# A change to a kernel

A Trainium2 kernel in Tile. Each change is traced through the code before it is run; then its result is given, and at the end why.

## The inputs

From the reference program:

~~~python
D_MODEL = 1024
BATCH = 1
SEQ = 512
DEPTH = 1
DEC_BATCH = 1
DEC_SEQ = 1024
PAST_LEN = 128
D_FF = 2816
MIX_WIDTH = D_MODEL
RG_WIDTH = D_MODEL // 4
RG_HEADS = 4
RG_BW = RG_WIDTH // RG_HEADS
RG_C = 8.0
CONV_W = 4
CONV_LEFT = 2
ATT_HEADS = 4
HEAD_DIM = D_MODEL // 16
ATT_WIDTH = ATT_HEADS * 2 * HEAD_DIM
F_WIDTH = MIX_WIDTH - RG_WIDTH - ATT_WIDTH
F_GROUPS = 4
F_GW = F_WIDTH // F_GROUPS
Q_BLOCK = 128
SPLITS = [RG_WIDTH, 2 * RG_WIDTH, 2 * RG_WIDTH + ATT_WIDTH, 2 * RG_WIDTH + 2 * ATT_WIDTH, 2 * RG_WIDTH + 3 * ATT_WIDTH]
V_OFF = 2 * RG_WIDTH + 2 * ATT_WIDTH
IN_WIDTH = 2 * RG_WIDTH + 3 * ATT_WIDTH + F_WIDTH
ALPHA = (2.0 * DEPTH) ** 0.25
BETA = (8.0 * DEPTH) ** -0.25
LN_EPS = 1e-5
NORM_EPS = 1e-5
kernel_name = 'hymba_rglru_diffattn_fnet_macaron_encoder'
~~~

The reference program's inputs, by name, type and shape:

~~~text
x_prompt: float32 [1, 512, 1024]
x_sample: float32 [1, 1024, 1024]
ln_g: float32 [1, 3, 1024]
ln_b: float32 [1, 3, 1024]
ffn1_wg: float32 [1, 1024, 2816]
ffn1_wu: float32 [1, 1024, 2816]
ffn1_wd: float32 [1, 2816, 1024]
ffn2_wg: float32 [1, 1024, 2816]
ffn2_wu: float32 [1, 1024, 2816]
ffn2_wd: float32 [1, 2816, 1024]
w_in: float32 [1, 1024, 2304]
conv_w: float32 [1, 4, 256]
conv_b: float32 [1, 256]
rg_wa: float32 [1, 2, 4, 64, 64]
rg_ba: float32 [1, 2, 256]
rg_wx: float32 [1, 2, 4, 64, 64]
rg_bx: float32 [1, 2, 256]
rg_lambda: float32 [1, 2, 256]
lambda_qk: float32 [1, 4, 64]
subln_g: float32 [1, 128]
w_out: float32 [1, 1024, 1024]
~~~

## The kernel

This version passes the check below. Parts that the changes do not touch are left out, as marked.

~~~python
# ... lines 1 to 6 stand in the diff
import concourse.tile as tile
from concourse import mybir
from concourse.bass_utils import run_bass_kernel_spmd
from concourse.masks import make_identity
dt = mybir.dt
F32, F32R, F16, BF16 = dt.float32, dt.float32r, dt.float16, dt.bfloat16
# ... lines 13 to 15 left out
DRAM = bass.MemoryType.DRAM
P = 128
D = 1024
KD = D // P
FF = 2816
CH = 512
SEQS = (512, 1024)
RG, HEADS, HD = 256, 4, 64
ATT = HEADS * 2 * HD
# ... lines 25 to 28 left out
OFF_Q, OFF_K, OFF_V, OFF_F = 2 * RG, 2 * RG + ATT, 2 * RG + 2 * ATT, 2 * RG + 3 * ATT
PASSES = ((0, 0), (0, 1), (1, 0))
DIST0 = 896
NCH, TPC = 3, CH // P
QC = 256
EARLY, LATE = 3, 2
# ... lines 35 to 41 left out
BATCH = 4
POOLED = lambda t: t % 2 == 0
# ... lines 44 to 52 stand in the diff
HALF = ROWS // 2
HT = HALF // 2 * P
UNITS = 5
# ... lines 56 to 63 stand in the diff
def run(steps):
    for _ in steps:
        pass
class Steps:
    def __init__(self, *parts):
        self.parts, self.done = chain(*parts), 0
# ... lines 70 to 74 left out
def along(steps, others, share):
    for n, _ in enumerate(steps):
        while others.done < int(share(n)):
            next(others, None)
    run(others)
class Kernel:
# ... lines 81 to 86 stand in the diff
        return self.ps.tile([P] + shape, F32, tag=tag, name=tag, bufs=self.banks[tag])
    @contextmanager
# ... lines 89 to 95 stand in the diff
    def split(self, hi, lo, src):
        self.nc.scalar.copy(hi, src)
        self.nc.vector.tensor_sub(lo, src, f32(hi))
    def mm3(self, out, lhs, rhs, first, last, onto=False):
        for n, (l, r) in enumerate(PASSES):
# ... lines 101 to 107 stand in the diff
        return w
    def transposed(self, xt, col, x):
        ps = self.psum("big", [KD, P])
# ... lines 111 to 139 stand in the diff
            ts = range(t0, min(t0 + BATCH, part.stop))
            n = len(ts)
# ... lines 142 to 148 left out
            for t in ts:
                k = t - t0
                nc.scalar.activation(self.slot("b", [D], BF16), rows[t], AF.Square, bias=mean[:, k:k + 1],
                                     accum_out=var[:, k:k + 1])
            nc.vector.tensor_scalar(var, var, 1.0 / D, EPS / ALPHA ** 2, op0=ALU.mult, op1=ALU.add)
# ... lines 154 to 218 stand in the diff
        sums = self.consts.tile([P, 2, HALF, 1], F32, name=f"sums{n}")
        def load(p):
            ws = []
            for w in (wg, wu):
                raw = self.slot("w", [KD, PAIR])
                nc.sync.dma_start(raw, w[:, p * PAIR:(p + 1) * PAIR].rearrange("(k p) f -> p k f", p=P))
                ws.append(raw)
            return ws
        def load_down(p):
# ... lines 228 to 236 stand in the diff
        class Weights:
            def __init__(s, raw):
                s.a11, s.a21 = raw[:, :h, :P], raw[:, :h, P:]
                s.a12, s.a22 = raw[:, h:, :P], raw[:, h:, P:]
            def made(s, k):
                if k == 0:
                    x = s.a12
                elif k == 1:
                    x = s.a11
                elif k == 2:
                    x = s.s1 = self.slot("b", [h, P])
                    nc.vector.tensor_add(x, s.a21, s.a22)
                elif k == 3:
                    x = s.s2 = self.slot("b", [h, P])
                    nc.vector.tensor_sub(x, s.s1, s.a11)
                elif k == 4:
                    x = s.s1
                    nc.vector.tensor_sub(x, s.a12, s.s2)
                elif k == 5:
                    x = s.s2
                    nc.vector.tensor_sub(x, s.a11, s.a21)
                else:
                    x = s.a22
                w = self.slot("a", [2, h, P], F32R)
                self.split(w[:, 0], w[:, 1], x)
                return w
        def quarter():
            return self.slot("t", [HT])
        def product(ps, w, k, onto=False):
# ... lines 266 to 299 stand in the diff
                nc.scalar.activation(g, x, AF.Silu)
                got[i, j] = g
# ... lines 302 to 307 left out
        def down(got, ws, t, last):
            j, sl = t // 3, slice(t % 3 * P, (t % 3 + 1) * P)
            pd = self.psum("big", [D])
            for dh in range(2):
                cols = slice(dh * CH, (dh + 1) * CH)
                for i in range(2):
                    self.mm3(pd[:, cols], lambda l: got[i, j][:, l, sl], lambda r: ws[i][:, r, cols], i == 0, i == 1)
            acc = {"accum_out": sums[:, half, t, :]} if last else {}
            nc.vector.scalar_tensor_tensor(accs[t], pd, 0.5 / ALPHA, accs[t], op0=ALU.mult, op1=ALU.add, **acc)
        def norm(half, accs, parts):
            params = self.ln_params(which)
# ... lines 319 to 326 stand in the diff
                    w, k = todo.pop(0)
# ... lines 328 to 384 stand in the diff
        w_in = self.ins["w_in"][0]
        def block(off, out):
            made = []
            def prepare():
                made.append(self.weights(w_in[:, off:off + P].rearrange("(k p) f -> p k f", p=P)))
            def chunk(c):
                xt, w = xts[c](), made[0]
                ps = self.psum("big", [CH])
                for k in range(KD):
                    self.mm3(ps, lambda l: w[:, l, k, :], lambda r: xt[r][:, k, :], k == 0, k == KD - 1)
                q, c0 = CHUNKS[c]
                out(q, slice(c0, c0 + CH), ps)
            return prepare, chunk
        def plain(name, j):
            def out(q, sl, ps):
                e = self.slot("b", [CH])
                nc.scalar.copy(e, ps)
                nc.sync.dma_start(self.scr[name, q][j, :, sl], e)
            return out
        def queries_or_keys(h, j):
            sc = HD ** -0.5 * 2.0 ** (2 * (h + 1))
            def out(q, sl, ps):
                e = [self.slot("b", [CH], F32R) for _ in range(2)]
                if j == 0:
                    nc.scalar.mul(e[0], ps, sc)
                    nc.vector.scalar_tensor_tensor(e[1], ps, sc, f32(e[0]), op0=ALU.mult, op1=ALU.subtract)
                else:
                    self.split(e[0], e[1], ps)
# ... lines 413 to 416 left out
        def values(j):
# ... lines 418 to 421 left out
            def chunk(c):
                xt = xts[c]()
                q, c0 = CHUNKS[c]
                for t in range(TPC):
                    ps = self.psum("big", [2 * P])
                    for k in range(KD):
                        self.mm3(ps, lambda l: xt[l][:, k, t * P:(t + 1) * P], lambda r: made[k // 4][:, r, k % 4, :],
                                 k == 0, k == KD - 1)
                    e = self.slot("b", [2 * P])
                    nc.scalar.copy(e, ps)
                    nc.sync.dma_start(self.scr["v", q][c0 // P + t, :, j * 2 * P:(j + 1) * 2 * P], e)
            return prepare, chunk
        blocks = [block(o + j * P, plain(n, j)) for n, o in (("rx", 0), ("rg", RG)) for j in range(2)]
        blocks += [block(OFF_F + j * P, plain("f", j)) for j in range(2)]
        blocks += [values(j) for j in range(2)]
# ... lines 437 to 442 stand in the diff
                if n == EARLY - 1 and c + 1 < NCH:
                    xts[c + 1]()
                chunk(c)
                yield
        for prepare, chunk in blocks[EARLY:-LATE]:
# ... lines 448 to 451 left out
        for prepare, _ in blocks[-LATE:]:
# ... lines 453 to 457 left out
    def rglru_consts(self):
        nc, ins, c = self.nc, self.ins, self.consts
# ... lines 460 to 471 left out
        l4, z, e, s2, poly = v[:, 5], v[:, 0], v[:, 1], v[:, 2], v[:, 3]
# ... lines 473 to 487 left out
        for j in range(2):
# ... lines 489 to 495 stand in the diff
            for hf in range(2):
# ... lines 497 to 500 left out
        return gw
    def rglru(self, q, S, gw):
# ... lines 503 to 518 stand in the diff
            hs = []
# ... lines 520 to 526 stand in the diff
                        nc.scalar.activation(o[:, c * CH:(c + 1) * CH], ps, AF.Sigmoid, bias=self.ba[:, d, g, cb:cb + 1])
# ... lines 528 to 534 stand in the diff
                nc.vector.scalar_tensor_tensor(m, m, 1.0, r, op0=ALU.add, op1=ALU.mult)
# ... lines 536 to 540 left out
                else:
                    nc.vector.tensor_tensor_scan(m[:, ::-1], a[:, ::-1], i[:, ::-1], 0.0, op0=ALU.mult, op1=ALU.add)
# ... lines 543 to 555 stand in the diff
            yield
    def attention_consts(self):
        nc, c = self.nc, self.consts
        lq = self.slot("b", [4, HD])
        nc.sync.dma_start(lq.rearrange("p a b -> p (a b)"),
                          self.ins["lambda_qk"][0].rearrange("a b -> (a b)")[None, :].to_broadcast([P, 4 * HD]))
        nc.vector.tensor_mul(lq[:, 0::2, :], lq[:, 0::2, :], lq[:, 1::2, :])
        self.lam = c.tile([P, 4], F32, name="lam")
# ... lines 564 to 568 left out
        nc.sync.dma_start(self.subg, self.ins["subln_g"][0][:, None])
# ... lines 570 to 576 stand in the diff
    def attention(self, blocks, dist, others):
        nc = self.nc
        JQ = QC // P
        def ready(q, h):
            if q == 1 and h > 0:
                return (1, KD - 1, 0) in self.mixed
            return len(self.projected) >= (2 * NCH * (h + 1) if q == 0 and h < HEADS - 1 else 2 * NCH * (HEADS - 1) + 2)
        def load(q, h):
            while not ready(q, h):
                next(others)
            S = SEQS[q]
            if S > CH:
# ... lines 589 to 595 stand in the diff
                nc.sync.dma_start(f32(qs[s]), f32(self.scr["qk", q, h, 0])[i].rearrange("(c p) s -> p c s", p=HD))
                yield
                for hl in range(2):
                    nc.sync.dma_start(f32(kd[s, hl]), f32(self.scr["qk", q, h, 1])[hl].rearrange("(c p) s -> p c s", p=HD))
                    yield
            nc.sync.dma_start(vv, self.scr["v", q][:, :, h * P:(h + 1) * P].rearrange("t p e -> p t e"))
        packs, chunks, pairs = {}, {}, []
        def scores(q, h, qb):
            S = SEQS[q]
# ... lines 605 to 607 left out
            if j == 0:
                zz = self.tiny("zz", [JQ, 2])
# ... lines 610 to 618 stand in the diff
            for c in range(2):
                ps = self.psum("big", [S]) if S > CH else both[:, c]
# ... lines 621 to 631 left out
        def weigh(q, h, qb, sb, mx):
            NB, j = SEQS[q] // P, qb % JQ
            chunk = chunks[q, h, qb // JQ]
# ... lines 635 to 641 stand in the diff
                    chunk[1] = pairs[0][:, qb // JQ % 2]
            wt = chunk[1]
# ... lines 644 to 651 left out
        def values(q, h, qc):
            NB = SEQS[q] // P
            zz, wt = chunks.pop((q, h, qc))
            vv = packs[q, h][2]
            po = self.psum("mm", [QC])
            for kb in range(NB):
                nc.tensor.matmul(po, vv[:, kb, :], wt[:, kb, :], start=kb == 0, stop=kb == NB - 1)
            o = self.slot("b", [2, QC])
            o, sq = o[:, 0], o[:, 1]
            nc.scalar.copy(o, po)
            nc.scalar.square(sq, po)
            ms = self.tiny("ms", [2, JQ])
            nc.vector.scalar_tensor_tensor(ms[:, 0], zz[:, :, 0], EPS, zz[:, :, 0], op0=ALU.mult, op1=ALU.mult)
# ... lines 665 to 670 left out
            yield
            pb = self.psum("mm", [QC])
            for j in range(JQ):
                nc.tensor.transpose(pb[:, j * P:(j + 1) * P], ms[:, 1, j:j + 1].to_broadcast([P, P]), self.ident)
            nc.vector.scalar_tensor_tensor(o, o, self.subg, pb, op0=ALU.mult, op1=ALU.mult)
            y = self.slot("b", [2, QC], F32R)
            self.split(y[:, 0], y[:, 1], o)
            nc.sync.dma_start(f32(self.scr["y", q, 2 + h])[:, :, qc * QC:(qc + 1) * QC].rearrange("a p s -> p a s"), f32(y))
            self.mixed[q, 2 + h, qc * QC] = 1
        heads = list(dict.fromkeys((q, h) for q, h, _ in blocks))
        loads = [load(*head) for head in heads]
# ... lines 682 to 700 left out
        for tail in tails:
            run(tail)
# ... lines 703 to 712 stand in the diff
            pieces = [(0, fp)]
            if H > N:
# ... lines 715 to 721 stand in the diff
            return fs
# ... lines 723 to 730 left out
        for cb in range(2):
# ... lines 732 to 734 left out
            for t in range(0, S // P, 2):
                ps = self.psum("big", [2, 2 * P])
                for i in range(2):
# ... lines 738 to 744 stand in the diff
        def table():
            if order:
# ... lines 747 to 749 left out
        for tiles, sl, mirror in parts:
# ... lines 751 to 755 left out
            for t in tiles:
                table()
                tab = tabs.pop(0)
                for cs in range(2):
                    for cb in range(2):
                        self.mm3(pss[cb][:, cs if mirror else 0], lambda l: abs_[cb][l][:, t, cs * P:(cs + 1) * P],
                                 lambda r: tab[:, cs, r], t == tiles[0] and cs == 0 and (mirror or cb == 0),
                                 t == tiles[-1] and cs == 1 and (mirror or cb == 1))
            for cb in range(2):
                if mirror:
                    c = self.slot("b", [2, N])
                    nc.scalar.copy(c[:, 1], pss[cb][:, 0])
                    nc.vector.tensor_add(c[:, 0], c[:, 1], pss[cb][:, 1])
                    nc.vector.tensor_sub(c[:, 1], c[:, 1], pss[cb][:, 1])
                    for i, to in enumerate((sl, mirror)):
                        self.split(ys[cb][0][:, to], ys[cb][1][:, to], c[:, i])
# ... lines 772 to 779 left out
    def out_proj(self, c, src, accs, beside=None):
        nc = self.nc
        w_out = self.ins["w_out"][0]
        q, c0 = CHUNKS[c]
        if beside:
# ... lines 785 to 792 stand in the diff
        for e in (0, 1, 6, 7, 2, 3, 4, 5):
            parts = range(c0, c0 + CH, QC) if 2 <= e < 6 else (c0,)
            while not all((q, e, s) in self.mixed for s in parts):
                yield
            nc.sync.dma_start(f32(yt[e]), f32(self.scr["y", q, e])[:, :, c0:c0 + CH].rearrange("a p s -> p a s"))
# ... lines 798 to 804 stand in the diff
            for t in range(TPC):
                ps = self.psum("mm", [2 * P])
                for e in range(KD):
                    self.mm3(ps, lambda l: yt[e][:, l, t * P:(t + 1) * P], lambda r: ws[e // 4][:, r, e % 4, :], e == 0, e == KD - 1)
                if beside:
                    x = self.slot("b", [2 * P])
                    nc.sync.dma_start(x, src[t][:, sl])
                else:
                    x = accs[t][:, sl]
                nc.vector.scalar_tensor_tensor(x, ps, 1.0 / ALPHA, x, op0=ALU.mult, op1=ALU.add,
                                               accum_out=self.sums[:, c, t, dq:dq + 1])
# ... lines 816 to 818 left out
    def run(self):
        tc, nc, ins = self.tc, self.nc, self.ins
        with ExitStack() as ctx:
            self.consts = c = ctx.enter_context(tc.tile_pool(name="consts", bufs=1))
            self.small = ctx.enter_context(tc.tile_pool(name="small", bufs=4))
            dram = ctx.enter_context(tc.tile_pool(name="dram", bufs=1, space=DRAM))
            self.shared = ctx.enter_context(tc.tile_pool(name="shared", bufs=1))
            self.ident = c.tile([P, P], F32, name="ident")
            make_identity(nc, self.ident)
            self.mhalf = c.tile([P, 4], F32, name="mhalf")
            nc.vector.memset(self.mhalf, -0.5)
            self.ones = c.tile([P, 1], F32, name="ones")
            nc.vector.memset(self.ones, 1.0)
            self.sums = c.tile([P, NCH, TPC, 4], F32, name="sums")
# ... lines 833 to 850 left out
            def tables():
                yield
                pieces = [(self.scr["chan", q].rearrange("a p n -> p a n"), ins["chan"][q].rearrange("a p n -> p a n"))
                          for q in range(2)]
                pieces += [(self.scr["dft", q][t, :, cs], ins[f"dft{q}"][t, :, cs])
                           for q in range(2) for t in range(ins[f"dft{q}"].shape[0]) for cs in range(2)]
                for n, (to, table) in enumerate(pieces):
                    b = self.slot("b", [2, FN], F32R)
                    nc.gpsimd.dma_start(b, table)
# ... lines 860 to 902 stand in the diff
    return b.astype(np.uint32).view(np.float32)
# ... lines 904 to 915 left out
    for q, S in enumerate(SEQS):
        t = []
        for tiles, sl, _ in fourier_parts(S):
# ... lines 919 to 933 left out
    arrays, ins = {}, {}
# ... lines 935 to 937 left out
        ins[name] = nc.dram_tensor(f"in_{name}", a.shape, dt.from_np(a.dtype), kind="ExternalInput").ap()
    outs = [nc.dram_tensor(f"out_{i}", (1, S, D), F32, kind="ExternalOutput").ap() for i, S in enumerate(SEQS)]
# ... lines 940 to 943 left out
~~~

## The check

Each version is built for the chip and then run in the instruction-level simulator with its race detector on. The run must end, and the outputs must be finite and agree with the reference within bounds. A version can fail by a data race, a semaphore race, a deadlock, NaN or inf, wrong values, a read of memory that it has not written, or a refusal by the build. The simulator fills memory that was never written with NaN and refuses most reads of bytes that still belong to an earlier tile. Tile gives a tile its slot at its first write; tiles of one tag take their slots in the order in which the code first writes them, while other ready work may be reordered; a deadlock over slots is found when the kernel is built. The race detector takes semaphore waits and drains, with what follows from them, as order. Queue order serves between TensorE's matmuls and transposes, except in the row-tile case below; on another engine it does not order a compute instruction's write after an earlier compute instruction's read, whatever the distance. It also counts as data races, when nothing orders them, two engines on one PSUM bank and 32-partition quadrant, reads included; two matmuls from different row tiles of one tiling mode into one bank and quadrant; and two Pool instructions in which different Q7 cores both read or both write the same 16 partitions, the cores being counted from each operand's start partition. A wait on an engine's compute instruction covers its earlier compute instructions. Most reads of SBUF or PSUM bytes last written under another tensor's name are refused, padding included.

## Change 1, to the kernel above

~~~diff
--- before.py
+++ after.py
@@ -1,6 +1,6 @@
 import math
 from contextlib import ExitStack, contextmanager
-from itertools import chain, islice
+from itertools import chain, cycle, islice
 import numpy as np
 import concourse.bacc as bacc
 import concourse.bass as bass
@@ -44,9 +44,10 @@
 MIXER = lambda nc, q, qb: nc.vector
 LOOK = (2, 3)
 CHUNKS = ((0, 0), (1, 0), (1, CH))
-SLOTS = {"xt": 6, "w": 5}
-MIXER_SLOTS = {"a": 14, "r": 2, "b": 3}
-FFN_SLOTS = {"a": 12, "b": 3, "t": 8, "h": 5}
+SLOTS = {"xt": 6, "w": 5, "x": 6, "p": 2, "a": 5, "b": 3}
+TURNS, TURNS_LATE = "axaxapaxaxapx", "apaxaapax"
+MIXER_SLOTS = {"r": 2, "m": 4}
+FFN_SLOTS = {"t": 7, "h": 5}
 MIXER_BANKS = {"big": 3, "mm": 2}
 FFN_BANKS = {"up": 4, "big": 2}
 ROWS = sum(SEQS) // P
@@ -56,8 +57,9 @@
 PAIR = 2 * P
 NP = FF // PAIR
 SEVEN = range(7)
+STAGE = 2
 PREP = 3
-SCRATCH = 4096
+SCRATCH = 2048
 SQ_SCALE = 2.0 ** 64
 def f32(ap):
     return ap.bitcast(F32)
@@ -81,6 +83,8 @@
     def __init__(self, tc, ins, outs):
         self.tc, self.nc, self.ins, self.outs = tc, tc.nc, ins, outs
     def slot(self, tag, shape, dtype=F32):
+        if tag == "any":
+            tag = next(self.turns)
         pool, bufs = (self.shared, SLOTS) if tag in SLOTS else (self.pool, self.slots)
         return pool.tile([P] + shape, dtype, tag=tag, name=tag, bufs=bufs[tag])
     def psum(self, tag, shape):
@@ -89,7 +93,7 @@
     def phase(self, name, slots, banks):
         with self.tc.tile_pool(name=name, bufs=1, reuse_waits="tile") as self.pool, \
                 self.tc.tile_pool(name=f"{name}_ps", bufs=1, space=PSUM, reuse_waits="tile") as self.ps:
-            self.slots, self.banks = slots, banks
+            self.slots, self.banks, self.raw = slots, banks, "r" if "r" in slots else "a"
             yield
     def tiny(self, tag, shape):
         return self.small.tile([P] + shape, F32, tag=tag, name=tag)
@@ -101,7 +105,7 @@
             self.nc.tensor.matmul(out, lhs(l), rhs(r), start=first and n == 0, stop=last and n == 2, skip_group_check=onto)
     def weights(self, src):
         _, a, b = src.shape
-        raw = self.slot("r", [a, b])
+        raw = self.slot(self.raw, [a, b])
         self.nc.sync.dma_start(raw, src)
         w = self.slot("w", [2, a, b], F32R)
         self.split(w[:, 0], w[:, 1], raw)
@@ -111,29 +115,45 @@
         for k in range(KD):
             self.nc.tensor.transpose(ps[:, k, :], x[:, k * P:(k + 1) * P], self.ident)
         self.split(xt[0][:, :, col:col + P], xt[1][:, :, col:col + P], ps)
-    def load_rows(self, src):
+    def load_rows(self, src, tag):
         xs = []
         for row in src:
-            x = self.slot("a", [D])
+            x = self.slot(tag, [D])
             self.nc.sync.dma_start(x, row)
             xs.append(x)
         return xs
-    def columns(self, rows, ready=lambda: None, after=lambda: None):
+    def columns(self, rows):
         made = []
         def get():
             if not made:
-                ready()
                 made.append([self.slot("xt", [KD, CH], F32R) for _ in range(2)])
                 for t, x in enumerate(rows()):
                     self.transposed(made[0], t * P, x)
-                after()
+            return made[0]
+        return get
+    def columns_to(self, rows, to):
+        for t, row in enumerate(rows):
+            x, = self.load_rows([row], "p")
+            yield
+            xt = [self.slot("a", [KD, P], F32R) for _ in range(2)]
+            self.transposed(xt, 0, x)
+            for l in range(2):
+                self.nc.sync.dma_start(f32(to[l])[:, :, t * P:(t + 1) * P], f32(xt[l]))
+            yield
+    def columns_from(self, src):
+        made = []
+        def get():
+            if not made:
+                made.append([self.slot("xt", [KD, CH], F32R) for _ in range(2)])
+                for x, l in zip(made[0], src):
+                    self.nc.sync.dma_start(f32(x), f32(l))
             return made[0]
         return get
     def ln_params(self, i):
-        p = self.slot("w", [2, D])
-        for j, n in enumerate(("ln_g", "ln_b")):
-            self.nc.sync.dma_start(p[:, j, :], self.ins[n][0][i:i + 1, :].to_broadcast([P, D]))
-        return p
+        ps = [self.slot("p", [D]) for _ in range(2)]
+        for p, n in zip(ps, ("ln_g", "ln_b")):
+            self.nc.sync.dma_start(p, self.ins[n][0][i:i + 1, :].to_broadcast([P, D]))
+        return ps
     def layer_norm(self, rows, sums, params, dst=None, part=range(TPC)):
         nc = self.nc
         for t0 in part[::BATCH]:
@@ -154,65 +174,75 @@
             nc.gpsimd.tensor_tensor(rs, var, self.mhalf[:, :n], op=ALU.pow)
             for t in ts:
                 a, k = rows[t], t - t0
-                nc.vector.scalar_tensor_tensor(a, a, mean[:, k:k + 1], params[:, 0, :], op0=ALU.add, op1=ALU.mult)
+                nc.vector.scalar_tensor_tensor(a, a, mean[:, k:k + 1], params[0], op0=ALU.add, op1=ALU.mult)
             for t in ts:
                 a, k = rows[t], t - t0
                 if POOLED(t):
                     nc.scalar.activation(a, a, AF.Identity, scale=rs[:, k:k + 1])
-                    nc.gpsimd.tensor_add(a, a, params[:, 1, :])
+                    nc.gpsimd.tensor_add(a, a, params[1])
                 else:
-                    nc.vector.scalar_tensor_tensor(a, a, rs[:, k:k + 1], params[:, 1, :], op0=ALU.mult, op1=ALU.add)
+                    nc.vector.scalar_tensor_tensor(a, a, rs[:, k:k + 1], params[1], op0=ALU.mult, op1=ALU.add)
                 if dst is not None:
                     STORE(nc, t).dma_start(dst[t], a)
-    def turned(self, rows):
-        fs = []
-        for x in rows:
-            ps = self.psum("big", [KD, P])
-            for k in range(KD):
-                self.nc.tensor.transpose(ps[:, k, :], x[:, k * P:(k + 1) * P], self.ident)
-            f = self.slot("a", [KD, P])
-            self.nc.scalar.copy(f, ps)
-            fs.append(f)
-        return fs
-    def seven(self, turned):
+    def seven(self, rows, store, order, add):
         nc = self.nc
+        h = KD // 2
+        for n, r in order:
+            x, y = rows(r)
+            xa, xb, ya, yb = x[:, :CH], x[:, CH:], y[:, :CH], y[:, CH:]
+            if n == 2:
+                add.tensor_tensor(xa, ya, xa, op=ALU.subtract)
+            elif n == 3:
+                add.tensor_tensor(xa, yb, xa, op=ALU.subtract)
+            elif n == 5:
+                add.tensor_tensor(ya, yb, ya, op=ALU.subtract)
+            elif n == 6:
+                add.tensor_tensor(xb, xb, xa, op=ALU.subtract)
+            v = (xb, xa, xa, xa, yb, ya, xb)[n]
+            ps = self.psum("big", [KD, P])[:, :h]
+            for k in range(h):
+                nc.tensor.transpose(ps[:, k, :], v[:, k * P:(k + 1) * P], self.ident)
+            store(n, r, ps)
+            yield
+    def operands(self):
         xt = [self.slot("xt", [UNITS, 2, HT], F32R) for _ in range(6)]
         h = KD // 2
-        def store(n, r, x):
+        def pieces(n):
             done = 0
             while done < h:
                 u = n * h + done
                 m = min(h - done, UNITS - u % UNITS)
-                to = xt[u // UNITS][:, u % UNITS:u % UNITS + m, :, r * P:(r + 1) * P]
-                self.split(to[:, :, 0], to[:, :, 1], x[:, done:done + m])
+                yield done, done + m, xt[u // UNITS][:, u % UNITS:u % UNITS + m]
                 done += m
+        def store(n, r, ps):
+            for k0, k1, to in pieces(n):
+                to = to[:, :, :, r * P:(r + 1) * P]
+                self.split(to[:, :, 0], to[:, :, 1], ps[:, k0:k1])
         def operand(n, k):
             u = n * h + k
             return xt[u // UNITS][:, u % UNITS]
-        def steps():
-            t1s, t2s = [], []
-            for n in SEVEN:
-                for r, (f, g) in enumerate(turned):
-                    b11, b21, b12, b22 = f[:, :h], f[:, h:], g[:, :h], g[:, h:]
-                    if n in (0, 1, 4):
-                        store(n, r, (b21, b11, None, None, b22)[n])
-                        continue
-                    if n == 2:
-                        nc.vector.tensor_sub(b11, b12, b11)
-                        x = b11
-                    elif n == 3:
-                        nc.vector.tensor_sub(b11, b22, b11)
-                        x = b11
-                    elif n == 5:
-                        nc.vector.tensor_sub(b12, b22, b12)
-                        x = b12
-                    else:
-                        nc.vector.tensor_sub(b21, b21, b11)
-                        x = b21
-                    store(n, r, x)
-                yield
-        return operand, steps()
-    def ffn(self, n, which, src, dst, first=None, beside=iter(()), meanwhile=iter(())):
+        return pieces, store, operand
+    def operands_to(self, rows, scr, order):
+        def store(n, r, ps):
+            e = self.slot("a", [KD // 2, 2, P], F32R)
+            self.split(e[:, :, 0], e[:, :, 1], ps)
+            self.nc.sync.dma_start(f32(scr[n])[:, :, :, r * P:(r + 1) * P], f32(e))
+        return self.seven(rows, store, order, self.nc.vector)
+    def operands_from(self, scr):
+        pieces, _, operand = self.operands()
+        for n in SEVEN:
+            for k0, k1, to in pieces(n):
+                self.nc.sync.dma_start(f32(to), f32(scr[n])[:, k0:k1])
+        return operand
+    def pairs(self, src):
+        held = {}
+        def get(r):
+            if r not in held:
+                held.clear()
+                held[r] = self.load_rows([src[r], src[r + HALF // 2]], "p")
+            return held[r]
+        return get
+    def ffn(self, n, which, src, dst, scr, first=False, beside=iter(()), staged=iter(()), meanwhile=iter(())):
         nc = self.nc
         h = KD // 2
         wg, wu, wd = (self.ins[f"ffn{n}_{w}"][0] for w in ("wg", "wu", "wd"))
@@ -228,9 +258,9 @@
             out = []
             for i in range(2):
                 f0 = p * PAIR + i * P
-                raw = self.slot("a", [D])
+                w = self.slot("w", [2, D], F32R)
+                raw = f32(w[:, 1])
                 nc.sync.dma_start(raw, wd[f0:f0 + P, :])
-                w = self.slot("w", [2, D], F32R)
                 self.split(w[:, 0], w[:, 1], raw)
                 out.append(w)
             return out
@@ -266,34 +296,41 @@
             for c in range(h):
                 x = operand(k, c)
                 self.mm3(ps, lambda l: w[:, l, c, :], lambda r: x[:, r], not onto and c == 0, c == h - 1, onto)
-        def up(p, m, w, got, between):
+        def up(m, w, got, between):
             b = self.psum("up", [CH])[:, :HT]
             product(b, w(), 0)
+            yield
             a = self.psum("up", [CH])[:, :HT]
             product(a, w(), 1)
             s = quarter()
             nc.scalar.copy(s, a)
             nc.vector.tensor_add(s, s, b)
             out(m, got, 0, 0, s)
+            yield
             c = self.psum("up", [CH])[:, :HT]
             product(c, w(), 2)
             p5 = quarter()
             nc.scalar.copy(p5, c)
             between()
+            yield
             product(a, w(), 3, True)
             s = quarter()
             nc.scalar.copy(s, a)
+            yield
             product(c, w(), 4, True)
             nc.vector.tensor_add(s, s, c)
             out(m, got, 0, 1, s)
             between()
+            yield
             product(a, w(), 5, True)
             nc.scalar.copy(s2 := quarter(), a)
             nc.vector.tensor_add(s2, s2, p5)
             out(m, got, 1, 1, s2)
             between()
+            yield
             product(a, w(), 6, True)
             out(m, got, 1, 0, a)
+            yield
         def out(m, got, i, j, x):
             if m == 0:
                 g = x if (i, j) != (1, 0) else quarter()
@@ -319,8 +356,7 @@
             for part in parts:
                 self.layer_norm(accs, sums[:, half], params, dst[half * HALF:(half + 1) * HALF], part)
                 yield
-        def prepared(ws):
-            todo = [(w, k) for w in ws for k in SEVEN]
+        def prepared(todo):
             made = []
             def get():
                 while todo and len(made) <= PREP:
@@ -328,57 +364,67 @@
                     made.append(w.made(k))
                 return made.pop(0)
             return get
+        ready = iter(())
         if first:
-            operand = first
-            accs = self.load_rows(src[:HALF])
+            rows = self.load_rows(src[:HALF], "x")
+            raws = load(0)
+            _, store, operand = self.operands()
+            ready = self.seven(lambda r: rows[r::3], store, [(k, r) for k in SEVEN for r in range(3)], nc.gpsimd)
+            run(islice(ready, 6))
         else:
             raws = load(0)
-            accs = self.load_rows(src[:HALF])
-            operand, steps = self.seven([self.turned(accs[r::3]) for r in range(3)])
-            run(steps)
-        norms = iter(())
+            operand = self.operands_from(scr[0])
+        staging = self.operands_to(self.pairs(src[HALF:]), scr[1], [(k, r) for r in range(3) for k in SEVEN])
+        norms = accs = None
         for half in range(2):
-            if first or half:
-                raws = load(0)
             tiles = []
             for p in range(NP):
-                w = prepared([Weights(r) for r in raws])
                 got = {}
+                left = [Weights(r) for r in raws]
                 def between():
                     if tiles:
                         tiles.pop(0)()
-                    else:
+                    elif norms:
                         next(norms, None)
-                up(p, 0, w, got, between)
-                if p + 1 < NP:
-                    raws = load(p + 1)
-                if half and p == 0:
-                    run(norms)
-                    accs = self.load_rows(src[HALF:])
-                ws = load_down(p)
-                up(p, 1, w, got, between)
-                while tiles:
-                    between()
-                next(beside, None)
-                tiles = [lambda got=got, ws=ws, t=t, last=p == NP - 1: down(got, ws, t, last) for t in range(HALF)]
-            if half == 0:
-                fs = [self.turned(self.load_rows(src[HALF:][r::3])) for r in range(3)]
-                operand, steps = self.seven(fs)
-                next(steps)
-                next(steps)
-                for _ in steps:
-                    if tiles:
-                        tiles.pop(0)()
+                    if STAGE <= p:
+                        next(staging, None)
+                if p:
+                    w = prepared([(x, k) for x in left for k in SEVEN])
+                    products = chain(*(up(m, w, got, between) for m in range(2)))
+                else:
+                    w = prepared([(x, k) for k in SEVEN for x in left])
+                    products = chain(*zip(up(0, w, got, between), up(1, w, got, between)))
+                for i, _ in enumerate(products):
+                    if not p and i % 2:
+                        run(islice(ready, 3))
+                    if i == len(SEVEN) - 1:
+                        if p + 1 < NP:
+                            raws = load(p + 1)
+                        ws = load_down(p)
                 while tiles:
                     tiles.pop(0)()
+                if p == 0:
+                    if norms:
+                        run(norms)
+                    accs = self.load_rows(src[half * HALF:(half + 1) * HALF], "x")
+                next(beside, None)
+                order = range(HALF) if p < NP - 1 else (3, 0, 1, 2, 4, 5)
+                tiles = [lambda got=got, ws=ws, t=t, last=p == NP - 1: down(got, ws, t, last) for t in order]
+            run(staging)
+            if half == 0:
+                raws = load(0)
+                operand = self.operands_from(scr[1])
+                for tile in tiles:
+                    tile()
                 norms = norm(0, accs, [range(0, 3), range(3, 6)])
+                staging = staged
             else:
                 run(beside)
-                params = norm(1, accs, [range(t, t + 1) for t in range(HALF)])
+                norms = norm(1, accs, [range(t, t + 1) for t in order])
                 for tile in tiles:
                     next(meanwhile, None)
                     tile()
-                    next(params)
+                    next(norms)
                 run(meanwhile)
     def project(self, xts):
         nc = self.nc
@@ -437,6 +483,7 @@
         blocks += [block(o + h * P, queries_or_keys(h, j)) for h in range(HEADS) for j, o in enumerate((OFF_Q, OFF_K))]
         for prepare, _ in blocks[:EARLY]:
             prepare()
+            yield
         for c in range(NCH):
             xts[c]()
             for n, (_, chunk) in enumerate(blocks[:EARLY]):
@@ -489,7 +536,7 @@
             nc.vector.tensor_scalar(self.cl[:, j].rearrange("p a b -> p (a b)"), z, (-8.0, 8.0)[j], None, op0=ALU.mult)
     def rglru_gates(self):
         nc = self.nc
-        gw = [self.slot("a", [2, 2, 2, P], F32R) for _ in range(2)]
+        gw = [self.slot("m", [2, 2, 2, P], F32R) for _ in range(2)]
         raw = self.slot("r", [2, 2, 2, P])
         nc.vector.memset(raw, 0.0)
         for g, n in enumerate(("rg_wa", "rg_wx")):
@@ -503,16 +550,16 @@
         nc = self.nc
         nch = S // CH
         for cb in range(2):
-            rx = self.slot("a", [S])
+            rx = self.slot("any", [S])
             nc.sync.dma_start(rx, self.scr["rx", q][cb])
-            xc = self.slot("a", [S])
+            xc = self.slot("any", [S])
             nc.vector.tensor_scalar(xc, rx, self.cw[:, 2, cb:cb + 1], self.cb[:, cb:cb + 1], op0=ALU.mult, op1=ALU.add)
             for j, o in ((0, -2), (1, -1), (3, 1)):
                 d, s = slice(max(0, -o), S - max(0, o)), slice(max(0, o), S + min(0, o))
                 nc.vector.scalar_tensor_tensor(xc[:, d], rx[:, s], self.cw[:, j, cb:cb + 1], xc[:, d], op0=ALU.mult, op1=ALU.add)
             xs = []
             for c in range(nch):
-                x = self.slot("a", [2, CH], F32R)
+                x = self.slot("any", [2, CH], F32R)
                 self.split(x[:, 0], x[:, 1], xc[:, c * CH:(c + 1) * CH])
                 xs.append(x)
             yield
@@ -520,7 +567,7 @@
             for d in range(2):
                 gates = []
                 for g in range(2):
-                    o = self.slot("a", [S])
+                    o = self.slot("any", [S])
                     for c in range(nch):
                         ps = self.psum("mm", [CH])
                         self.mm3(ps, lambda l: gw[l][:, d, g, cb, :], lambda r: xs[c][:, r], True, True)
@@ -528,7 +575,7 @@
                     gates.append(o)
                     yield
                 r, i = gates
-                a, m = self.slot("a", [S]), self.slot("a", [S])
+                a, m = self.slot("any", [S]), self.slot("any", [S])
                 nc.scalar.activation(a, r, AF.Exp, scale=self.cl[:, 0, d, cb:cb + 1])
                 nc.scalar.activation(r, r, AF.Tanh, scale=self.cl[:, 1, d, cb:cb + 1])
                 nc.vector.tensor_mul(m, a, a)
@@ -543,13 +590,13 @@
                 hs.append(m)
                 yield
             nc.vector.tensor_add(hs[0], hs[0], hs[1])
-            g = self.slot("a", [S])
+            g = self.slot("any", [S])
             nc.sync.dma_start(g, self.scr["rg", q][cb])
             nc.scalar.activation(g, g, AF.Gelu_apprx_tanh)
             nc.vector.tensor_mul(g, g, hs[0])
             for c in range(nch):
                 sl = slice(c * CH, (c + 1) * CH)
-                y = self.slot("a", [2, CH], F32R)
+                y = self.slot("any", [2, CH], F32R)
                 self.split(y[:, 0], y[:, 1], g[:, sl])
                 nc.sync.dma_start(f32(self.scr["y", q, cb])[:, :, sl].rearrange("a p s -> p a s"), f32(y))
                 self.mixed[q, cb, c * CH] = 1
@@ -570,7 +617,7 @@
         nc.vector.tensor_scalar(self.subg, self.subg, 1.0 - LAM_INIT, None, op0=ALU.mult)
     def distances(self):
         nc = self.nc
-        t, d = (self.slot("a", [DIST0 + SEQS[1]], F16) for _ in range(2))
+        t, d = (self.slot("m", [DIST0 + SEQS[1]], F16) for _ in range(2))
         nc.gpsimd.iota(t, pattern=[[-1, DIST0 + SEQS[1]]], base=DIST0, channel_multiplier=1, allow_small_or_imprecise_dtypes=True)
         nc.vector.scalar_tensor_tensor(d, t, -1.0, t, op0=ALU.mult, op1=ALU.min)
         return d
@@ -589,7 +636,7 @@
                 qv, kd = self.slot("xt", [4, S], F32R), self.slot("xt", [2, 2, S], F32R)
                 qs, vv = qv[:, 0:2], f32(qv[:, 2]).rearrange("p (b e) -> p b e", e=P)
             else:
-                qs, kd, vv = self.slot("a", [2, S], F32R), self.slot("w", [2, 2, S], F32R), self.slot("a", [S // P, P])
+                qs, kd, vv = self.slot("any", [2, S], F32R), self.slot("w", [2, 2, S], F32R), self.slot("any", [S // P, P])
             packs[q, h] = qs, kd, vv
             for i in range(2):
                 s = slice(i * HD, (i + 1) * HD)
@@ -610,9 +657,9 @@
                 chunks[q, h, qb // JQ] = [zz, None]
             zz = chunks[q, h, qb // JQ][0]
             if S > CH:
-                sb = [self.slot("a", [S]) for _ in range(2)]
+                sb = [self.slot("any", [S]) for _ in range(2)]
             else:
-                sb = self.slot("a", [2, S])
+                sb = self.slot("any", [2, S])
                 sb = [sb[:, c] for c in range(2)]
                 both = self.psum("big", [2, S])
             mx = self.tiny("mx", [4])
@@ -635,7 +682,7 @@
             zz = chunk[0]
             if j == 0:
                 if NB * QC == D:
-                    chunk[1] = self.slot("a", [NB, QC])
+                    chunk[1] = self.slot("any", [NB, QC])
                 else:
                     if qb % (2 * JQ) == 0:
                         pairs[:] = [self.slot("xt", [2, NB, QC])]
@@ -703,10 +750,10 @@
     def fnet(self, q, S):
         nc = self.nc
         H, N = S // 2, FN
-        ct = self.slot("a", [2, 2 * P], F32R)
+        ct = self.slot("any", [2, 2 * P], F32R)
         nc.sync.dma_start(f32(ct), f32(self.scr["chan", q]).rearrange("a p n -> p a n"))
         def folded(cb):
-            f, fp = self.slot("a", [S]), self.slot("a", [S])
+            f, fp = self.slot("any", [S]), self.slot("any", [S])
             nc.sync.dma_start(f, self.scr["f", q][cb])
             nc.vector.tensor_add(fp[:, :H], f[:, :H], f[:, H:])
             nc.vector.tensor_sub(fp[:, H:], f[:, :H], f[:, H:])
@@ -715,7 +762,7 @@
                 nc.vector.tensor_add(f[:, :N], fp[:, :N], fp[:, N:H])
                 nc.vector.tensor_sub(fp[:, N:H], fp[:, :N], fp[:, N:H])
                 pieces = [(0, f[:, :N]), (N, fp[:, N:])]
-            fs = self.slot("w" if S > CH else "a", [2, S], F32R)
+            fs = self.slot("w" if S > CH else "any", [2, S], F32R)
             for at, x in pieces:
                 sl = slice(at, at + x.shape[1])
                 self.split(fs[:, 0, sl], fs[:, 1, sl], x)
@@ -738,7 +785,7 @@
                     self.mm3(ps[:, i, :], lambda l: fs[:, l, (t + i) * P:(t + i + 1) * P], lambda r: ct[:, r, :], True, True)
                 self.split(ab[0][:, t:t + 2], ab[1][:, t:t + 2], ps)
                 yield
-        ys = [[self.slot("a", [S], F32R) for _ in range(2)] for _ in range(2)]
+        ys = [[self.slot("any", [S], F32R) for _ in range(2)] for _ in range(2)]
         parts = fourier_parts(S)
         order = [t for tiles, _, _ in parts for t in tiles]
         tabs = []
@@ -785,8 +832,6 @@
             pairs = [self.slot("w", [2, 2, CH], F32R) for _ in range(2)]
             four = self.slot("xt", [KD // 2, 2, CH], F32R)
             yt = [p[:, i] for p in pairs for i in range(2)] + [four[:, i] for i in range(4)]
-        elif c == NCH - 1:
-            yt = [self.slot("a", [2, CH], F32R) for _ in range(KD)]
         else:
             yts = [self.slot("xt", [KD // 2, 2, CH], F32R) for _ in range(2)]
             yt = [y[:, i] for y in yts for i in range(4)]
@@ -798,7 +843,8 @@
             if e % 2:
                 yield
         if not beside:
-            accs += self.load_rows(src)
+            accs += self.load_rows(src, "x")
+            self.turns = cycle(TURNS_LATE)
         for dq in range(4):
             sl = slice(dq * 2 * P, (dq + 1) * 2 * P)
             ws = [self.weights(w_out[i * CH:(i + 1) * CH, sl].rearrange("(k p) f -> p k f", p=P)) for i in range(2)]
@@ -860,43 +906,50 @@
                     nc.sync.dma_start(f32(to), f32(b))
                     if n % 2:
                         yield
-            xts = [self.columns(lambda c=c: self.load_rows(chunk(x1, c))) for c in range(NCH)]
+            scr = [[[dram.tile([P, KD // 2, 2, HT], F32R, name=f"ops{n}{i}{k}") for k in SEVEN] for i in range(2)] for n in range(2)]
+            cols = [dram.tile([P, KD, CH], F32R, name=f"cols{l}") for l in range(2)]
+            xts = [self.columns_from(cols)] + [self.columns(lambda c=c: self.load_rows(chunk(x1, c), "x")) for c in range(1, NCH)]
+            project = self.project(xts)
             def begun():
                 xts[0]()
                 yield
+                for _ in islice(project, EARLY):
+                    yield
             with self.phase("ffn1", FFN_SLOTS, FFN_BANKS):
-                self.ffn(1, 0, xs, x1, beside=tables(), meanwhile=begun())
+                self.ffn(1, 0, xs, x1, scr[0], True, tables(), self.columns_to(chunk(x1, 0), cols), begun())
             with self.phase("mixer", MIXER_SLOTS, MIXER_BANKS):
-                first = self.mixer(xts, x1, x2, x1p, chunk)
+                self.mixer(project, x1, x2, x1p, chunk, scr[1][0])
             with self.phase("ffn2", FFN_SLOTS, FFN_BANKS):
-                self.ffn(2, 2, x2, outs, first=first)
-    def mixer(self, xts, x1, x2, x1p, chunk):
+                self.ffn(2, 2, x2, outs, scr[1])
+    def mixer(self, project, x1, x2, x1p, chunk, scr):
+        self.turns = cycle(TURNS)
         self.rglru_consts()
         self.attention_consts()
         gw = self.rglru_gates()
         recurrent = Steps(*(self.rglru(q, S, gw) for q, S in enumerate(SEQS)))
-        project = self.project(xts)
         run(islice(project, 10))
         dist = self.distances()
         along(islice(project, FIRST - 10), recurrent, RPACE)
         blocks = [[(q, h, b) for h in range(HEADS) for b in range(S // P)] for q, S in enumerate(SEQS)]
         accs = [[] for _ in range(NCH)]
+        def norm(c, rows):
+            params = self.ln_params(1)
+            self.layer_norm(rows, self.sums[:, c], params, chunk(x2, c))
+        def first_norm():
+            norm(0, self.load_rows(x1p, "x"))
+            yield
+        order = [(k, r) for r in range(3) for k in SEVEN]
+        staging = self.operands_to(self.pairs(x2[:HALF]), scr, order)
         others = Steps(project, self.fnet(0, SEQS[0]), self.fnet(1, SEQS[1]),
-                       self.out_proj(0, chunk(x1, 0), None, beside=x1p), self.out_proj(1, chunk(x1, 1), accs[1]))
+                       self.out_proj(0, chunk(x1, 0), None, beside=x1p), first_norm(),
+                       self.out_proj(1, chunk(x1, 1), accs[1]))
         along(self.attention(blocks[0] + blocks[1], dist, others), others, PACE)
-        accs[0] += self.load_rows(x1p)
-        params = self.ln_params(1)
-        for c in range(2):
-            self.layer_norm(accs[c], self.sums[:, c], params, chunk(x2, c))
-        rows = accs[0] + accs[1]
-        operand, steps = self.seven([self.turned(rows[r:HALF:3]) for r in range(3)])
-        last = self.out_proj(2, chunk(x1, 2), accs[2])
-        for n, _ in enumerate(last):
-            if n >= 4:
-                next(steps, None)
-        run(steps)
-        self.layer_norm(accs[2], self.sums[:, 2], params, chunk(x2, 2))
-        return operand
+        norm(1, accs[1])
+        run(islice(staging, len(SEVEN)))
+        for _ in self.out_proj(2, chunk(x1, 2), accs[2]):
+            next(staging, None)
+        run(staging)
+        norm(2, accs[2])
 def _r12(x):
     b = np.asarray(x, np.float32).view(np.uint32).astype(np.uint64)
     b = (b + 0x7FF + ((b >> 12) & 1)) & 0xFFFFF000
~~~

### Trace

1. Diff walk.
 - Imports gain `cycle`.
 - SLOTS moves "a" (5) and "b" (3) to the shared pool and adds "x" (6) and "p" (2); the mixer keeps "r" 2 and "m" 4, the ffn "t" 7 and "h" 5. SCRATCH halves and STAGE = 2 is new.
 - `slot("any")` draws a tag from `self.turns`. `self.raw` chooses "r" or "a" for raw weights.
 - `load_rows` takes a tag. `columns_to`/`columns_from` pass chunk 0 through DRAM. `ln_params` returns two "p" tiles.
 - `seven` subtracts on row tiles and then transposes into "big" banks; it is now a generator over (n, r). `operands`, `operands_to`, `operands_from` and `pairs` fill the six "xt" tiles directly or through DRAM.
 - `load_down` loads raw weights into half of a "w" tile.
 - `up` becomes a generator, and the `ffn` body is reordered around `ready`, `staging`, `norms` and `products`.
 - Mixer tiles become "any", "m" or "x". The norm of chunk 0 moves into `others`, and the run at the end passes `scr` and `project`.

2. Space, in bytes per partition. xt is 6 × 16384 = 98304 (`[KD, CH]` fp32), w 5 × 8192 = 40960, x 24576, p 8192, a 20480, b 6144; the shared sum is 198656. The ffn phase adds t 7 × 1536 = 10752 and h, whose allocation is left out; at `[2, HT]` it would be 15360. That gives 224768, plus 2048 of scratch = 226816 against 229376, leaving about 2,400 for consts and small. The printed consts are ident 512, sums 192 and a few small tiles, but several lines are left out, so the total cannot be formed. The old layout on the same assumption was 222208 + 4096 = 226304. The growth is 512; no finding rests on this.

3. Does the new `seven` compute the same operands? The old b11, b21, b12, b22 are xa, xb, ya, yb before the transpose. At n = 2 xa becomes ya − xa, at n = 3 yb − xa, at n = 5 ya becomes yb − ya, and at n = 6 xb − xa. `v = (xb, xa, xa, xa, yb, ya, xb)[n]` picks the matching piece each time, and transposing commutes with subtraction. For each r, n ascends in both orders used. The values agree. The rows are destroyed, but `accs = self.load_rows(src[half * HALF:(half + 1) * HALF], "x")` fetches them afresh.

4. Is the Pool form of the subtraction legal? `add.tensor_tensor(xa, ya, xa, ...)` with `nc.gpsimd` has all operands in SBUF row tiles on 128 partitions from partition 0. Each core stays on its own 16 partitions, as the Trainium skill's GPSIMD page describes for elementwise work. PSUM is read only by `self.split`, on Scalar and Vector. That closes.

5. In `load_down`, raw is `f32(w[:, 1])`, and the split writes hi to `w[:, 0]`, then lo = src − hi onto the raw bytes. `tensor_sub(lo, src, f32(hi))` is elementwise on identical addresses, and the scalar copy reads raw before Vector overwrites it, an access Tile tracks within the tile. The order of these accesses holds.

6. Which operand pieces exist before the first product of ffn1? With `first` True, `ready` is a generator of 21 steps in the order (k, r), k outer. `run(islice(ready, 6))` performs (0,0), (0,1), (0,2), (1,0), (1,1), (1,2). With h = 4 and UNITS = 5, n = 0 covers u = 0..3, all in xt[0]. n = 1 covers u = 4..7: xt[0] unit 4 and xt[1] units 0..2. Operand 2 is u = 8..11: xt[1] units 3 and 4, then xt[2] units 0 and 1. None of those four units is written yet, and xt[2] has had no write at all, so it holds no slot.

7. The remaining 15 steps are driven from the loop:
 `for i, _ in enumerate(products): if not p and i % 2: run(islice(ready, 3))`.
 The intended plan is that after i = 1 (product 0 for both m) n = 2 is stored, after i = 3 n = 3, and so on, with n = 6 after i = 9. Under a lazy interleaving product 2 runs at i = 4 and finds n = 2 and n = 3 stored. The question is whether the interleaving is lazy.

8. For p = 0 the line is `products = chain(*zip(up(0, w, got, between), up(1, w, got, between)))`. The star unpacks the zip into call arguments before `chain` is entered. Unpacking a zip pulls both generators until one stops. Each `up` yields seven times, so all fourteen product bodies run while `products` is being built. What `chain` receives is seven tuples `(None, None)`. The other branch, `chain(*(up(m, w, got, between) for m in range(2)))`, unpacks only two unstarted generators and stays lazy; the p = 0 branch does not.

9. Run by hand at half 0, p = 0 of ffn1. During the unpacking, up(0) and up(1) trace product(b, w(), 0) and then product(a, w(), 1): operands 0 and 1, stored. The third round traces `product(c, w(), 2)`. Inside it `x = operand(k, c)` gives xt[1][:, 3] for c = 0, xt[1][:, 4] for c = 1, xt[2][:, 0] and xt[2][:, 1]. The matmuls stream these as rhs. No traced instruction has written them, because `ready` has not moved past step 6. Could `between()` advance it? It touches `tiles` (empty), `norms` (None) and `staging` (only for STAGE <= p, 0 < 2); never `ready`. `w()` calls only `made`. Products 3 to 6 likewise read operands 3 to 6, in xt[2] to xt[5], all unwritten. The loop, where `ready` resumes, comes afterwards.

10. Can Tile repair this by reordering? Dependencies follow the order of tracing, so the later stores become writes after these reads, never producers of them. The reads therefore meet xt[1] units with no data, and tiles xt[2]..xt[5] with no slot. ffn1 is the first phase, so these bytes have no earlier owner that wrote them under this name.

11. Remaining places, briefly. In half 1, and in ffn2, `operands_from` stores all seven operands before any product, so eager unpacking does no harm there; `raws = load(p + 1)` at i = 6 merely comes after the products. In the mixer, x holds four `accs[1]` rows and TURNS_LATE draws x twice in nine, within six slots. `first_norm` comes after out_proj(0) has awaited all of q = 0, so no q = 0 `wt` can still need a "p" slot. The full slot order passes through left-out lines and is not settled here.

12. Weighing. The fault of step 9 is certain on every schedule and occurs in the first pass of the first ffn, before any mixer question. Its form is a read of never-written operand tiles. It could surface as a builder error for a tile without a slot, or as NaN, but the plainest class is an unwritten read. The forecast is failure by G.

Verdict before the run: it reads memory that it has not written, or goes out of bounds (chance of passing: 4 in 100).

### Result

The version deadlocked.

~~~text
DeadlockException: Deadlock detected!
Tile b_346 (needed by I-347, InstTensorTensor from kernel.py::281) is waiting for a slot of tag 'b' (without tag= or offset=, a tile's tag is its name) of pool 'shared' (bufs=3); all of that tag's slots are held by b_281, b_299, b_321.
Tile w_615 (needed by I-616, InstDMACopy from kernel.py::263) is waiting for a slot of tag 'w' (without tag= or offset=, a tile's tag is its name) of pool 'shared' (bufs=5); all of that tag's slots are held by w_197, w_199, w_607, w_609, w_611.
Tile x_673 (needed by I-674, InstDMACopy from kernel.py::122) is waiting for a slot of tag 'x' (without tag= or offset=, a tile's tag is its name) of pool 'shared' (bufs=6); all of that tag's slots are held by x_185, x_187, x_189, x_191, x_193, x_195.
Tile p_1633 (needed by I-1634, InstDMACopy from kernel.py::122) is waiting for a slot of tag 'p' (without tag= or offset=, a tile's tag is its name) of pool 'shared' (bufs=2); all of that tag's slots are held by p_1141, p_1143.
Tile big_577 (needed by I-578, InstMatmult from kernel.py::204) is waiting for a slot of tag 'big' (without tag= or offset=, a tile's tag is its name) of pool 'ffn1_ps' (bufs=2); all of that tag's slots are held by big_557, big_567.
If the tiles on a line above must be live at the same time, raise bufs= for their tag or give some of them another tag.
  line 993, in kernel: with tile.TileContext(nc) as tc:
~~~

## Why change 1 failed

Another version passed the same check. Against the failing version (the hunks that bear on the fault; 13 others are left out):

~~~diff
--- before.py
+++ after.py
@@ -259,13 +261,15 @@
             for i in range(2):
                 f0 = p * PAIR + i * P
                 w = self.slot("w", [2, D], F32R)
-                raw = f32(w[:, 1])
-                nc.sync.dma_start(raw, wd[f0:f0 + P, :])
-                self.split(w[:, 0], w[:, 1], raw)
+                for c0 in range(0, D, CH):
+                    raw = self.slot("d", [CH])
+                    nc.sync.dma_start(raw, wd[f0:f0 + P, c0:c0 + CH])
+                    self.split(w[:, 0, c0:c0 + CH], w[:, 1, c0:c0 + CH], raw)
                 out.append(w)
             return out
         class Weights:
-            def __init__(s, raw):
+            def __init__(s, raw, room=None):
+                s.room = room or (lambda: self.slot("b", [h, P]))
                 s.a11, s.a21 = raw[:, :h, :P], raw[:, :h, P:]
                 s.a12, s.a22 = raw[:, h:, :P], raw[:, h:, P:]
             def made(s, k):
@@ -274,10 +278,10 @@
                 elif k == 1:
                     x = s.a11
                 elif k == 2:
-                    x = s.s1 = self.slot("b", [h, P])
+                    x = s.s1 = s.room()
                     nc.vector.tensor_add(x, s.a21, s.a22)
                 elif k == 3:
-                    x = s.s2 = self.slot("b", [h, P])
+                    x = s.s2 = s.room()
                     nc.vector.tensor_sub(x, s.s1, s.a11)
                 elif k == 4:
                     x = s.s1
@@ -380,7 +384,11 @@
             tiles = []
             for p in range(NP):
                 got = {}
-                left = [Weights(r) for r in raws]
+                rooms = [[], []]
+                if not p:
+                    both = [self.slot("p", [2, h, P]) for _ in raws]
+                    rooms = [[iter((b[:, 0], b[:, 1])).__next__] for b in both]
+                left = [Weights(r, *room) for r, room in zip(raws, rooms)]
                 def between():
                     if tiles:
                         tiles.pop(0)()
@@ -393,7 +401,7 @@
                     products = chain(*(up(m, w, got, between) for m in range(2)))
                 else:
                     w = prepared([(x, k) for k in SEVEN for x in left])
-                    products = chain(*zip(up(0, w, got, between), up(1, w, got, between)))
+                    products = chain.from_iterable(zip(up(0, w, got, between), up(1, w, got, between)))
                 for i, _ in enumerate(products):
                     if not p and i % 2:
                         run(islice(ready, 3))
~~~

In block 0, `prepared([(x, k) for k in SEVEN for x in left])` alternates the two weights. `made` takes `self.slot("b", [h, P])` for `s1` at k = 2 and `s2` at k = 3. `s1` lives until the k = 4 split and `s2` until the k = 5 split, so before any is free the order asks for four: both `s1`, then both `s2`. Tag "b" has 3.

Tiles and instructions share one count; followed on from w_199 through the printed code, it makes b_281, b_299 and b_321 `s1`, `s1` and the first `s2`. b_346 is the second weight's `s2`, and I-347 is `nc.vector.tensor_sub(x, s.s1, s.a11)`. The earliest release, of b_281, needs the first weight's k = 4 split. Its "a" tile must be first written after the "a" tile made from b_346. That closes the cycle. The rule is the slot order stated under "The check"; the message supplies the holders. The w, x, p and big lines likely follow from stalled products.

The kernel before change 1 had `[(w, k) for w in ws for k in SEVEN]`, so one weight's pair finished before the next began.

The repair gives block 0 one "p" tile per weight holding both sums, through `room`. This cures the count. `chain.from_iterable` removes a separate fault.

On a chip. The build stops while the instructions are being ordered, so no program exists and nothing reaches a chip.

The trace in hindsight. Step 9's "`w()` calls only `made`" is true, and `ready` is not advanced there, but the step stopped too soon: `made` calls `self.slot("b", [h, P])`, and its live tiles were never counted under the new order. Two weights times `s1` and `s2` is four, against `"b": 3`, all printed. Step 11 cleared half 1 and ffn2 of the eager unpacking only; their block 0 uses the same order and count of "b" tiles (not run). Step 12 was wrong to call the unwritten read certain on every schedule and to forecast that class: the slots allow no schedule at all.

Steps 7 and 8 were right that `chain(*zip(...))` traces all fourteen products first. The message agrees: the tiles of the "big" line, big_557 and big_567 (held) and big_577 (waiting), are numbered far after b_346 and ten apart. Counted back from w_607 over the three n = 4 steps of seven numbers each, they are the n = 3 steps, whose stores must wait for the stalled product 3. Step 9's reads of unwritten operands therefore stand in the traced code, but the build stopped at the slots, so their result is not run. The passing version lacks that fault: `chain.from_iterable` lets `ready` advance between rounds.

To carry over. When a change interleaves two sequences that each hold scratch tiles across steps, count the tiles of that tag live together in the new order, and check whether the release needs a tile of another tag that is queued behind the blocked one.
